# A change to a kernel

A Trainium2 kernel in raw Bass. Each change is traced through the code before it is run; then its result is given, and at the end why.

## The inputs

From the reference program:

~~~python
D_MODEL = 1024
BATCH = 1
SEQ = 1024
DEPTH = 1
DEC_BATCH = 8
DEC_SEQ = 4
PAST_LEN = 8192
PAGE_SIZE = 128
HEAD_DIM = 128
MIX_WIDTH = D_MODEL // 2
N_HEADS = MIX_WIDTH // HEAD_DIM
N_BRANCH = 3
CONV_W = 4
D_FF = 4 * D_MODEL
CHUNK = 64
EPS = 1e-6
_SPLIT_SIZES = [MIX_WIDTH] * 4 + [N_HEADS] * 2 \
    + [MIX_WIDTH] * 4 + [N_HEADS] * 2 \
    + [MIX_WIDTH] * 4 \
    + [D_MODEL] * N_BRANCH
IN_COLS = sum(_SPLIT_SIZES)
kernel_name = "hybrid_mlstm_gdn_hgrn2_decode_step"
_drawn_inputs = setup_inputs
def setup_inputs(seed: int = 0) -> dict:
    key = jax.random.key(seed)
    ks = iter(jax.random.split(key, 32))
    def nrm(shape, s):
        return jax.random.normal(next(ks), shape, jnp.float32) * s
    W, H, Dh, D = MIX_WIDTH, N_HEADS, HEAD_DIM, D_MODEL
    dt = jnp.exp(jax.random.uniform(next(ks), (DEPTH, H), jnp.float32, math.log(1e-3), math.log(1e-1)))
    inp = {}
    inp['x_prompt'] = nrm((BATCH, SEQ, D), 1.0)
    inp['x_sample'] = nrm((DEC_BATCH, DEC_SEQ, D), 1.0)
    inp['state_mlstm_C'] = nrm((DEPTH, DEC_BATCH, H, Dh, Dh), 0.3)
    inp['state_mlstm_n'] = nrm((DEPTH, DEC_BATCH, H, Dh), 0.3)
    inp['state_mlstm_m'] = nrm((DEPTH, DEC_BATCH, H), 1.0)
    inp['state_gdn_S'] = nrm((DEPTH, DEC_BATCH, H, Dh, Dh), 0.3)
    inp['state_gdn_conv'] = nrm((DEPTH, DEC_BATCH, CONV_W - 1, 3 * W), 1.0)
    inp['state_hgrn_S'] = nrm((DEPTH, DEC_BATCH, H, Dh, Dh), 0.5)
    inp['norm1_w'] = 1.0 + nrm((DEPTH, D), 0.1)
    inp['w_in'] = nrm((DEPTH, D, IN_COLS), D ** -0.5)
    inp['ml_i_bias'] = nrm((DEPTH, H), 0.1)
    inp['ml_f_bias'] = jnp.linspace(3.0, 6.0, H, dtype=jnp.float32) + nrm((DEPTH, H), 0.1)
    inp['ml_norm_w'] = 1.0 + nrm((DEPTH, W), 0.1)
    inp['gd_conv_w'] = nrm((DEPTH, CONV_W, 3 * W), 0.5)
    inp['gd_A_log'] = jnp.log(jax.random.uniform(next(ks), (DEPTH, H), jnp.float32, 1.0, 16.0))
    inp['gd_dt_bias'] = dt + jnp.log(-jnp.expm1(-dt))
    inp['gd_norm_w'] = 1.0 + nrm((DEPTH, Dh), 0.1)
    inp['hg_lb_logits'] = nrm((DEPTH, W), 0.5)
    inp['hg_norm_w'] = 1.0 + nrm((DEPTH, W), 0.1)
    inp['w_branch'] = nrm((DEPTH, N_BRANCH, W, D), W ** -0.5)
    inp['w_out'] = nrm((DEPTH, D, D), D ** -0.5)
    inp['norm2_w'] = 1.0 + nrm((DEPTH, D), 0.1)
    inp['w_up'] = nrm((DEPTH, D, D_FF), D ** -0.5)
    inp['w_down'] = nrm((DEPTH, D_FF, D), 0.5 * D_FF ** -0.5)
    inp['final_norm_w'] = 1.0 + nrm((D,), 0.1)
    return inp
def setup_inputs(seed=0):
    import zlib
    import numpy as np
    out = dict(_drawn_inputs(seed))
    spreads = {}
    factors = {}
    for name, (base, spread) in spreads.items():
        noise = np.random.default_rng([zlib.crc32(name.encode()), seed]).standard_normal(out[name].shape)
        drawn = base * np.exp(spread * noise) if base else spread * noise
        out[name] = __import__('jax').numpy.asarray(drawn.astype(out[name].dtype))
    for name, factor in factors.items():
        out[name] = (out[name] * factor).astype(out[name].dtype)
    return out
~~~

## The kernel

This version passes the check below. Parts that the changes do not touch are left out, as marked.

~~~python
import math
from collections import namedtuple
from contextlib import ExitStack
import numpy as np
import concourse.bass as bass
from concourse import mybir
ALU = mybir.AluOpType
ACT = mybir.ActivationFunctionType
F32 = mybir.dt.float32
F32R = mybir.dt.float32r
P = 128
D_MODEL = 1024
SEQ = 1024
DEC_BATCH = 8
DEC_SEQ = 4
NS = DEC_BATCH * DEC_SEQ
T = SEQ + NS
# ... lines 18 to 22 left out
D_FF = 4 * D_MODEL
EPS = 1e-6
KT = D_MODEL // P
CH = 128
NCH = SEQ // CH
RP = H * NCH
TG = 3
GN = T // TG
NPIECE = 3
# ... lines 32 to 44 left out
OUT0 = MERGE0 + 24
FFN0 = OUT0 + KT
FB = 8
FT = D_FF // P // FB
# ... lines 49 to 54 left out
PC_N1, PC_N2, PC_NF, PC_MLN, PC_GDN, PC_HGN, PC_LB, PC_CONV = 0, 8, 16, 24, 28, 29, 33, 37
PC_ALL = PC_CONV + CONV_W * 12
CC_ID, CC_ONE, CC_NEGP, CC_NEGS, CC_LEV, CC_SEGP, CC_SEGS, CC_IND = 0, 128, 256, 384, 416, 1312, 1824, 1952
# ... lines 58 to 61 left out
def lin(const, step, i):
    return i * step + const
class Steps:
    def __init__(self, sem, names, credit=0):
        self.sem, self.names, self.credit, self.at = sem, names, credit, 0
    def step(self, name):
        assert self.names[self.at % len(self.names)] == name, (name, self.names[self.at % len(self.names)])
        self.at += 1
        return self.sem, 1
    def after(self, name, n=0, ahead=0):
        return self.sem, lin(self.names.index(name) + 1 + self.credit + len(self.names) * ahead, len(self.names), n)
    def all_of(self, n):
        return self.sem, lin(self.credit, len(self.names), n)
class Tile:
    def __init__(self, base, step=0, i=0):
        self.base, self.stride, self.i = base, step, i
    def next(self, k=1):
        return Tile(self.base + k, self.stride, self.i)
    @property
    def slot(self):
        return self.base % 2
    def number(self, times=1, plus=0):
        return lin(self.base * times + plus, self.stride * times, self.i)
    def uses(self, plus=0):
        return lin(self.base // 2 + plus, self.stride // 2, self.i)
    def bank(self, g):
        return (TG * self.base + g) % 2
    def bank_uses(self, g, plus=0):
        return lin((TG * self.base + g) // 2 + plus, TG * self.stride // 2, self.i)
def build(nc, xT, w_proj, w_half, w_full, par, con, rowpar, segrow, m0, conv0, st_ml, st_mn, st_gd, st_hg,
          yT, p_C, p_n, p_m, p_S, p_conv, p_H, s_C, s_n, s_m, s_S, s_conv, s_H):
    proj = nc.dram_tensor("proj", (NPROJ, P, T), F32, kind="Internal").ap()
# ... lines 94 to 96 left out
    yd = nc.dram_tensor("yd", (12, P, T), F32, kind="Internal").ap()
    with ExitStack() as ctx:
        def sb(name, shape, dt=F32):
# ... lines 100 to 106 stand in the diff
        cst = sb("cst", [P, CC_ALL])
        prm = sb("prm", [P, PC_ALL])
        tok = sb("tok", [P, 5, NCH + 1, H])
        tokc = sb("tokc", [P, 5, H])
        lbt = sb("lbt", [P, 7, H])
        ident, ones = cst[:, CC_ID:CC_ID + P], cst[:, CC_ONE:CC_ONE + P]
        arena_of = {}
        def arena(stack, name, shape, dt=F32):
# ... lines 115 to 125 stand in the diff
            r_row = arena(a, "r_row", [RP + H, 7, CH])
            r_tokens = arena(a, "r_tok", [RP + H, 3, CH])
            r_m = arena(a, "r_m", [RP + H, CH])
# ... lines 129 to 140 left out
            r_b = r_row[:, ROW_U:ROW_ELW + 1, :]
            r_tok = {TOK_W: r_tokens[:, 0, :], TOK_EWS: r_tokens[:, 1, :], TOK_KD: r_tokens[:, 2, :], TOK_BETA: r_row[:, ROW_BETA, :],
                     TOK_NG: r_in[:, 3, :]}
# ... lines 144 to 149 stand in the diff
            u_o = arena(a, "u_o", [P, 2, T])
# ... lines 151 to 156 stand in the diff
            g_k = arena(a, "g_k", [P, N4])
            g_lf = arena(a, "g_lf", [P, N4])
# ... lines 159 to 175 left out
            g_bks = [g_x[:, 0:N4], g_dq[:, N4:2 * N4]]
            g_rrs = [g_rl, g_m[:, N4 // 2:N4 // 2 + CH]]
# ... lines 178 to 183 stand in the diff
            d_lt = arena(a, "d_lt", [P, N4])
            d_tt = arena(a, "d_tt", [P, N4])
# ... lines 186 to 193 left out
            arena(a, "d_gap1", [P, 10 * T + 64 - 9728 - N4])
# ... lines 195 to 214 left out
            arena(a, "d_gap2", [P, STATES_AT - (10 * T + 64 + 14 * N4 + 8 + 13 * C4s + 24)])
            d_Ss = arena(a, "d_Ss", [P, DEC_BATCH, H, HD])
            sx_lt, sx_tt, sx_at, sx_t, sx_x, sx_zs, sx_mt = [arena(a, f"sx_{n}", [P, C4s]) for n in ("lt", "tt", "at", "t", "x", "zs", "mt")]
            sx_vn, sx_vb, sx_kd = [arena(a, f"sx_{n}", [P, N4]) for n in ("vn", "vb", "kd")]
            GdBufs = namedtuple("GdBufs", "qk v z ze pb bc de db lt tt at t x zs mt vn vb kd r tokc")
# ... lines 220 to 225 stand in the diff
            b_l = arena(a, "b_l", [P, NCH, H, 32])
            b_e = arena(a, "b_e", [P, NCH, H, 32])
            b_u = arena(a, "b_u", [P, 256])
            arena(a, "b_gap1", [P, 17800 - 12672 - 256])
# ... lines 230 to 242 stand in the diff
            mx_h = arena(a, "mx_h", [P, 4 * H * NS])
            mx_bc = arena(a, "mx_bc", [P, 3 * H * NS])
# ... lines 245 to 248 left out
            m_Ns = arena(a, "m_Ns", [P, DEC_BATCH, H])
            m_vx = arena(a, "m_vx", [NS, 2 * DEC_BATCH * HD])
# ... lines 251 to 256 stand in the diff
            e_a = arena(a, "e_a", [P, T])
            e_b = arena(a, "e_b", [P, T])
# ... lines 259 to 264 stand in the diff
        x_ld = [sem(f"x_ld{k}") for k in range(KT)]
        w_loaded = [sem(f"w_loaded{s}") for s in range(2)]
        w_hi_made, w_lo_made, groups_done = sem("w_hi_made"), sem("w_lo_made"), sem("groups_done")
        bank_free = [sem(f"bank_free{b}") for b in range(2)]
        evacuated = sem("evacuated")
        stage_stored = [sem(f"stage_stored{s}") for s in range(2)]
        def steps(name, names, credit=0):
            return Steps(sem(name), names.split(), credit)
        def load_w(sp, t, src, kt=KT):
            if not (isinstance(t.i, int) and t.base < 2):
                sp.wait_ge(w_lo_made, t.number(plus=-1))
            sp.dma_start(w_raw[:, t.slot, 0:kt * P], src).then_inc(w_loaded[t.slot], 16)
        def load_f(sp, t, src, kt=KT):
            buf, loaded, _ = raw(t)
            sp.wait_ge(w_lo_made, t.number(plus=-2))
            sp.dma_start(buf[:, 0:kt * P], src).then_inc(loaded, 16)
# ... lines 281 to 287 stand in the diff
                act.wait_ge(groups_done, t.number(TG, -TG))
            buf, loaded, value = raw(t)
            act.wait_ge(loaded, value)
            nc.scalar.activation(w_hi[t.slot][:, 0:kt, :], buf[:, 0:kt * P].rearrange("p (k m) -> p k m", m=P),
                                 ACT.Copy).then_inc(w_hi_made, 1)
        def make_lo(pool, t, kt=KT):
            pool.wait_ge(w_hi_made, t.number(plus=1))
            nc.gpsimd.tensor_tensor(w_lo[t.slot][:, 0:kt, :], raw(t)[0][:, 0:kt * P].rearrange("p (k m) -> p k m", m=P),
                                    w_hi[t.slot][:, 0:kt, :].bitcast(F32), ALU.subtract).then_inc(w_lo_made, 1)
        def dense(pe, t, g, third, kt=KT, src=None, before=None, pieces=NPIECE):
            hi, lo = src or (xn_hi, xn_lo)
            b = t.bank(g)
            ks = range(kt) if third is None else range(kt * third // pieces, kt * (third + 1) // pieces)
            if ks[0] == 0:
                if g == 0:
                    pe.wait_ge(w_lo_made, t.number(plus=1))
                pe.wait_ge(bank_free[b], t.bank_uses(g, 1))
            cols = slice(g * GN, (g + 1) * GN)
            for k in ks:
                if before is not None:
                    before(g, k)
                last = None
                for n, (w, x) in enumerate(((w_hi, hi), (w_hi, lo), (w_lo, hi))):
                    last = nc.tensor.matmul(D[b][:, 0:GN], w[t.slot][:, k, :], x[:, k, cols],
                                            start=(k == 0 and n == 0), stop=(k == kt - 1 and n == 2))
                if k == kt - 1:
                    last.then_inc(groups_done, 1)
# ... lines 315 to 317 left out
        def evac_proj(act, t, g):
# ... lines 319 to 321 left out
            if g == 0 and not (isinstance(t.i, int) and t.base < 2):
                act.wait_ge(stage_stored[t.slot], lin(16 * stage_uses(t.base, t.slot), 8 * t.stride, t.i))
            act.wait_ge(groups_done, t.number(TG, g + 1))
            nc.scalar.activation(stage[:, t.slot, g * GN:(g + 1) * GN], D[t.bank(g)][:, 0:GN],
                                 ACT.Copy).then_inc(bank_free[t.bank(g)], 1)
            if g == TG - 1:
                act.wait_ge(bank_free[t.bank(2)], t.bank_uses(2, 2))
                act.wait_ge(bank_free[t.bank(1)], t.bank_uses(1, 2))
                at = GZ_TILE + 1 + t.base - LAST_Z if isinstance(t.i, int) and LAST_Z <= t.base < GD0 else t.number()
                act.dma_start(proj[at], stage[:, t.slot, :]).then_inc(stage_stored[t.slot], 16)
# ... lines 332 to 355 left out
        def evac_conv(act, t, g):
            c = t.base - CONV0
            buf = conv_in(c)
# ... lines 359 to 362 left out
            bank = D[t.bank(g)]
# ... lines 364 to 379 left out
        def conv_post(kind, eng, op, c):
# ... lines 381 to 383 left out
            def cols(g):
                return slice(g * GN, (g + 1) * GN)
# ... lines 386 to 569 left out
        class Filler:
# ... lines 571 to 581 left out
            def __call__(self):
                np_ = self.pieces
                total = self.n * TG * np_
# ... lines 585 to 644 left out
        def after_chunks(eng, n, of, out=None):
# ... lines 646 to 677 left out
        def hgrn_prep(kind, eng, n, ahead, part, sample):
# ... lines 679 to 780 left out
            if kind == "pool":
# ... lines 782 to 791 left out
                if part == 1:
# ... lines 793 to 803 left out
                    if sample:
                        g4 = "p (g c) -> p g c"
                        last = g_b[:, 0:C4].rearrange(g4, c=DEC_SEQ)[:, :, DEC_SEQ - 1:DEC_SEQ]
# ... lines 807 to 821 left out
        def hgrn(kind, eng, n, slot, sample, with_next=False):
# ... lines 823 to 1056 left out
        def rows(kind, eng, slot):
            last = CH - 1
# ... lines 1059 to 1070 left out
            if kind == "dve":
# ... lines 1072 to 1124 left out
                def ends(x):
# ... lines 1126 to 1254 left out
        def gdn(kind, eng, n, slot, sample, with_next=False, between=None):
# ... lines 1256 to 1633 left out
        def mlstm(kind, eng, n, slot, sample):
# ... lines 1635 to 1672 left out
            UB, ELW, EM = (hn(r_bc, k * C4) for k in range(3))
            if kind == "dve":
# ... lines 1675 to 1702 left out
                eng.tensor_tensor(tk(m_kt), tk(M[4]), tokc[0:N, TOK_EWS, :].unsqueeze(2).to_broadcast([N, H, HD]), ALU.mult).then_inc(*dve_.step("kt"))
# ... lines 1704 to 1717 left out
                if sample:
                    ends = r_bc[:, C4:2 * C4].rearrange("p (h b c) -> p b h c", b=DEC_BATCH, c=DEC_SEQ)[:, :, :, DEC_SEQ - 1]
# ... lines 1720 to 1727 left out
                else:
                    last = ELW[:, :, N - 1:N]
# ... lines 1730 to 1800 left out
            if kind == "pe":
# ... lines 1802 to 1848 left out
                else:
# ... lines 1850 to 1852 left out
                    for h in range(H):
                        i = eng.matmul(M[0][:, h:h + 1], tk(m_kt, h), ones[:, 0:1], start=True, stop=True)
# ... lines 1855 to 1857 left out
                i = eng.matmul(M[4][:, 0:C4], ones, m_sq[:, 0:C4], start=True, stop=True)
# ... lines 1859 to 1867 left out
                    slot()
        sums = " ".join(f"q{k}" for k in range(KT))
# ... lines 1870 to 1882 stand in the diff
                if kind == "act":
                    eng.wait_ge(*dve_.after(f"a{k - 2}"))
                    for g in range(TG):
                        cols = slice(g * GN, (g + 1) * GN)
                        ready(eng, k, (g,))
                        eng.activation(sqs[k % 2][:, cols], x[:, k, cols], ACT.Square).then_inc(*act_.step(f"q{k}{g}"))
                return
            if kind == "act":
                ready(eng, k)
                if k >= 2:
                    eng.wait_ge(*dve_.after(f"a{k - 2}"))
                eng.activation(sqs[k % 2], x[:, k, :], ACT.Square).then_inc(*act_.step(f"q{k}"))
            if kind == "dve":
                eng.wait_ge(*act_.after(f"q{k}"))
                if k == 0:
                    eng.tensor_copy(total, sqs[0]).then_inc(*dve_.step("a0"))
                else:
                    eng.wait_ge(*dve_.after(f"a{k - 1}"))
                    eng.tensor_tensor(total, total, sqs[k % 2], ALU.add).then_inc(*dve_.step(f"a{k}"))
        SQUARES = [(nsq[:, :], ntmp[:, :]), (stage[:, 0, :], stage[:, 1, :])]
        def first_sum(kind, eng, k):
            pair, (a, b) = k // 2, SQUARES[k // 2 % 2]
            if kind == "act":
                eng.wait_ge(x_ld[k], 16)
                if k >= 4:
                    eng.wait_ge(*nm_pe["1"].after(f"p{pair - 2}"))
                eng.activation((a, b)[k % 2], xin[:, k, :], ACT.Square).then_inc(*nm_act["1"].step(f"q{k}"))
            if kind == "dve" and k % 2:
                eng.wait_ge(*nm_act["1"].after(f"q{k}"))
                eng.tensor_tensor(a, a, b, ALU.add).then_inc(*nm_dve["1"].step(f"a{pair}"))
            if kind == "pe" and k % 2:
                eng.wait_ge(*nm_dve["1"].after(f"a{pair}"))
                for g in range(TG):
                    i = eng.matmul(M[g][:, 0:GN], ones, a[:, g * GN:(g + 1) * GN], start=k == 1, stop=k == KT - 1)
                    if k == KT - 1:
                        i.then_inc(*nm_pe["1"].step(f"s{g}"))
                if k < KT - 1:
                    i.then_inc(*nm_pe["1"].step(f"p{pair}"))
        LAG = 6
        PAIR = {(t, g): 2 * g + t for t in range(2) for g in range(TG)}
        def first_pair(kind, eng):
            banks = [[M[3], M[4], M[5]], [D[1], D[0], M[0]]]
            def evac(t, g):
                eng.wait_ge(groups_done, PAIR[t, g] + 1)
                b = Tile(t).bank(g)
                eng.activation(stage[:, t, g * GN:(g + 1) * GN], banks[t][g][:, 0:GN], ACT.Copy).then_inc(bank_free[b], 1)
            def store(t):
                eng.wait_ge(bank_free[0], 1 + 3)
                eng.wait_ge(bank_free[1], 1 + 2 + t)
                rows_ = 4 * H if t == ROWS_TILE else P
                eng.dma_start(proj[t, 0:rows_], stage[0:rows_, t, :]).then_inc(stage_stored[t], 16)
            if kind == "pe":
                for i in range(TG * KT + LAG):
                    for t, j in ((0, i), (1, i - LAG)):
# ... lines 1937 to 1948 left out
                        for n, (w, x) in enumerate(((w_hi, xn_hi), (w_hi, xn_lo), (w_lo, xn_hi))):
                            last = nc.tensor.matmul(banks[t][g][:, 0:GN], w[t][:, k, :], x[:, k, g * GN:(g + 1) * GN],
# ... lines 1951 to 1964 left out
        def norm_scale(kind, eng, which, x, total, rs, tmp, col, groups=range(TG)):
            act_, dve_, pe_ = nm_act[which], nm_dve[which], nm_pe[which]
            def cols(g):
                return slice(g * GN, (g + 1) * GN)
            def piece(i):
                return tmp[i % 2][:, cols(i // 2 % TG)]
            def root(g):
                eng.wait_ge(*pe_.after(f"s{g}"))
                eng.activation(rs[:, cols(g)], M[g][:, 0:GN], ACT.Ln, bias=EPS, scale=1.0 / D_MODEL).then_inc(*act_.step(f"l{g}"))
                eng.wait_ge(*act_.after(f"l{g}"))
                eng.activation(rs[:, cols(g)], rs[:, cols(g)], ACT.Exp, scale=-0.5).then_inc(*act_.step(f"r{g}"))
            if kind == "act":
                for g in range(1 if which == "1" else TG):
                    root(g)
                for i, (g, k) in enumerate(PIECES if which != "3" else ()):
                    if which == "1" and i in (4, 6):
                        root(i // 2 - 1)
                    eng.wait_ge(*dve_.after(f"s{i}"))
                    eng.activation(xn_hi[:, k, cols(g)], piece(i), ACT.Copy).then_inc(*act_.step(f"h{i}"))
            if kind == "dve" and which == "3":
                for g, k in PIECES:
                    if k == 0:
                        eng.wait_ge(*act_.after(f"r{g}"))
                    eng.scalar_tensor_tensor(x[:, k, cols(g)], x[:, k, cols(g)], prm[:, col + k:col + k + 1], rs[:, cols(g)], ALU.mult, ALU.mult).then_inc(*dve_.step(f"s{g}{k}"))
            elif kind == "dve":
                def low(i):
                    g, k = PIECES[i]
                    eng.wait_ge(*act_.after(f"h{i}"))
                    eng.tensor_tensor(xn_lo[:, k, cols(g)], piece(i), xn_hi[:, k, cols(g)].bitcast(F32), ALU.subtract).then_inc(*dve_.step(f"l{i}"))
                for i, (g, k) in enumerate(PIECES):
# ... lines 1995 to 1998 left out
                    eng.scalar_tensor_tensor(piece(i), x[:, k, cols(g)], prm[:, col + k:col + k + 1], rs[:, cols(g)], ALU.mult, ALU.mult).then_inc(*dve_.step(f"s{i}"))
# ... lines 2000 to 2002 left out
            if kind == "pe" and which == "3":
                eng.wait_ge(*dve_.after(f"a{KT - 2}"))
                for g in groups:
# ... lines 2006 to 2021 stand in the diff
        gate_sig, merged = sem("gate_sig"), sem("merged")
        mg_hi, mg_lo = sem("mg_hi"), sem("mg_lo")
        f_relu, f_sq, f_hi, f_lo, f_acc = sem("f_relu"), sem("f_sq"), sem("f_hi"), sem("f_lo"), sem("f_acc")
# ... lines 2025 to 2027 left out
        ybuf = [e_a[:, :], e_b[:, :]] + [e_3[:, k, :] for k in range(3)]
        def split_y(kind, eng, j):
            b, k, buf = ORDER[j // 4], j % 4, j % 5
            if kind == "sp":
# ... lines 2032 to 2037 left out
                if j >= 5:
                    eng.wait_ge(y_low, j - 4)
                eng.dma_start(ybuf[buf], yd[4 * b + k]).then_inc(y_ld[buf], 16)
            if kind == ("dve" if j < 4 else "act"):
                if j == 4 or j == 8:
                    eng.wait_ge(groups_done, TG * (NPROJ if j == 4 else MERGE0 + KT))
                eng.wait_ge(y_ld[buf], 16 * (j // 5 + 1))
                if j < 4:
                    eng.tensor_copy(Y_AT[b][0][:, k, :], ybuf[buf]).then_inc(y_high, 1)
                else:
                    eng.activation(Y_AT[b][0][:, k, :], ybuf[buf], ACT.Copy).then_inc(y_high, 1)
            if kind == "dve":
                eng.wait_ge(y_high, j + 1)
                eng.tensor_tensor(Y_AT[b][1][:, k, :], ybuf[buf], Y_AT[b][0][:, k, :].bitcast(F32), ALU.subtract).then_inc(y_low, 1)
        def split_merged(kind, eng, d):
            if kind == "act":
                eng.wait_ge(groups_done, TG * (MERGE0 + 16))
                eng.wait_ge(merged, TG * (16 + d + 1))
                eng.activation(xn_hi[:, d, :], acc[:, d, :], ACT.Copy).then_inc(mg_hi, 1)
            if kind == "dve":
                eng.wait_ge(mg_hi, d + 1)
                eng.tensor_tensor(xn_lo[:, d, :], acc[:, d, :], xn_hi[:, d, :].bitcast(F32), ALU.subtract).then_inc(mg_lo, 1)
        def merge_all(kind, eng):
# ... lines 2061 to 2064 left out
            for j0 in range(0, 24, 2):
# ... lines 2066 to 2076 left out
                if kind == "pe" and j0 % KT == 0:
                    eng.wait_ge(y_low, 4 * (j0 // KT + 1))
# ... lines 2079 to 2086 left out
        def merge_pair(kind, eng, j0, i=0, next_kt=4):
            nb = j0 // KT
            b = ORDER[nb]
            for s in range(2):
# ... lines 2091 to 2093 left out
                if kind == "gates":
                    if j0:
                        eng.wait_ge(merged, lin(TG * (j0 + s - 1), 2 * TG, i))
                    eng.dma_start(stage[:, s, :], proj[lin(GATE_TILE + KT * b + j0 % KT + s, 2, i)], ).then_inc(gate_ld[s], 16)
                if kind == "act":
                    make_hi(eng, t.next(), next_kt if s == 1 else 4)
                    eng.wait_ge(gate_ld[s], lin(16 * (j0 // 2 + 1), 16, i))
                    eng.activation(stage[:, s, :], stage[:, s, :], ACT.Sigmoid).then_inc(gate_sig, 1)
                if kind == "pool":
                    make_lo(eng, t.next(), next_kt if s == 1 else 4)
                if kind == "pe":
                    for g in range(TG):
                        dense(eng, t, g, None, 4, Y_AT[b])
                if kind == "dve":
                    eng.wait_ge(gate_sig, lin(j0 + s + 1, 2, i))
                    for g in range(TG):
                        cols = slice(g * GN, (g + 1) * GN)
                        eng.wait_ge(groups_done, t.number(TG, g + 1))
                        if nb == 0:
                            if j0 + s + g == 0:
                                eng.wait_ge(states_out, 16 * 3)
                            eng.tensor_tensor(acc[:, j0 % KT + s, cols], D[t.bank(g)][:, 0:GN], stage[:, s, cols], ALU.mult).then_inc(bank_free[t.bank(g)], 1)
                            eng.wait_ge(bank_free[t.bank(g)], t.bank_uses(g, 2))
                            eng.sem_inc(merged, 1)
                            continue
                        eng.tensor_tensor(e_c[:, cols], D[t.bank(g)][:, 0:GN], stage[:, s, cols], ALU.mult).then_inc(bank_free[t.bank(g)], 1)
                        eng.wait_ge(bank_free[t.bank(g)], t.bank_uses(g, 2))
                        if j0 + s + g:
                            eng.wait_ge(merged, lin(TG * (j0 + s) + g, 2 * TG, i))
                        a = acc[:, bass.ds(d, 1), cols].squeeze(1)
                        eng.tensor_tensor(a, a, e_c[:, cols], ALU.add).then_inc(merged, 1)
        def read_out(eng, t, groups=range(TG)):
            for g in groups:
                eng.wait_ge(bank_free[t.bank(g)], t.bank_uses(g, 2))
# ... lines 2128 to 2141 stand in the diff
            if kind == "pe":
# ... lines 2143 to 2158 stand in the diff
                more = not (last and m == FT + KT - 1)
                blk_groups = TG * FT
                if kind == "sp":
                    if m < FT:
                        load_f(eng, t, w_full[lin(KT + m, FT, i)])
                    else:
                        load_f(eng, t, w_half[lin(24 + m - FT, KT, i)], FT)
                if kind == "pool" and more:
                    make_lo(eng, t.next(), nkt)
                if kind == "act" and more:
                    make_hi(eng, t.next(), nkt)
# ... lines 2170 to 2212 stand in the diff
            return x.rearrange("b h k v -> k (b h) v")
        def flat_bh(x):
# ... lines 2215 to 2227 left out
        def mix_program(kind, eng):
# ... lines 2229 to 2235 left out
            for name, mixer, first, slots, slots_s, tiles_s in mixers:
# ... lines 2237 to 2302 left out
        def _(sp):
# ... lines 2304 to 2395 left out
            out(of_state(s_C), flat_bh(m_Cs), states_out)
            stored_all(sp, NPROJ)
# ... lines 2398 to 2405 stand in the diff
                if k % 2:
                    cols = slice(g * GN, (g + 1) * GN)
                    sp.wait_ge(*nm_dve["3"].after(f"s{g}{k}"))
                    sp.dma_start(yT[k - 1:k + 1, :, cols].rearrange("k p t -> p k t"), acc[:, k - 1:k + 1, cols]).then_inc(y_st, 16)
            sp.wait_ge(y_st, 16 * TG * KT // 2)
        @block.gpsimd
        def _(pool):
# ... lines 2413 to 2426 left out
            with pool.Fori(0, FB - 1) as i:
                ffn_block("pool", pool, i, False)
            ffn_block("pool", pool, FB - 1, True)
        @block.scalar
        def _(act):
            for b in range(2):
                act.sem_inc(bank_free[b], 1)
            act.preload_act_table_set("natural_log_exp_and_others")
            act.wait_ge(*lb_dve.after("d"))
            act.activation(lbt[:, 1, :], lbt[:, 0, :], ACT.Exp).then_inc(*lb_act.step("e"))
            act.wait_ge(*lb_dve.after("om"))
            act.activation(lbt[:, 6, :], lbt[:, 5, :], ACT.Ln).then_inc(*lb_act.step("ln"))
            for k in range(KT):
                if k == KT - 2:
                    make_hi(act, Tile(0))
                first_sum("act", act, k)
            make_hi(act, Tile(1))
            norm_scale("act", act, "1", xin, stage[:, 0, :], nrs[:, :], (nsq[:, :], ntmp[:, :]), PC_N1)
            mix_program("act", act)
            merge_all("act", act)
# ... lines 2447 to 2457 stand in the diff
            logits = prm[:, PC_LB:PC_LB + H]
            dve.tensor_tensor(lbt[:, 0, :], logits, logits, ALU.subtract).then_inc(*lb_dve.step("d"))
# ... lines 2460 to 2464 left out
            dve.tensor_tensor(lbt[:, 4, :], lbt[:, 3, :], lbt[:, 3, :], ALU.subtract).then_inc(*lb_dve.step("lb"))
# ... lines 2466 to 2471 left out
            norm_scale("dve", dve, "1", xin, stage[:, 0, :], nrs[:, :], (nsq[:, :], ntmp[:, :]), PC_N1)
            mix_program("dve", dve)
# ... lines 2474 to 2485 stand in the diff
            for k in range(KT):
                first_sum("pe", pe, k)
            mix_program("pe", pe)
# ... lines 2489 to 2499 stand in the diff
    c = np.zeros((P, CC_ALL), np.float32)
    c[:, CC_ID:CC_ID + P] = s == t
# ... lines 2502 to 2586 left out
~~~

## The check

Each version is built for the chip and then run in the instruction-level simulator with its race detector on. The run must end, and the outputs must be finite and agree with the reference within bounds. A version can fail by a data race, a semaphore race, a deadlock, NaN or inf, wrong values, a read of memory that it has not written, or a refusal by the build. The simulator fills memory that was never written with NaN and refuses most reads of bytes that still belong to an earlier tile.

## Change 1, to the kernel above

~~~diff
--- before.py
+++ after.py
@@ -100,7 +100,6 @@
             return ctx.enter_context(nc.sbuf_tensor(name, shape, dt))
         def sem(name):
             return ctx.enter_context(nc.semaphore(name))
-        xn_hi, xn_lo = sb("xn_hi", [P, KT, T], F32R), sb("xn_lo", [P, KT, T], F32R)
         w_raw = sb("w_raw", [P, 2, KT * P])
         w_hi, w_lo = [sb(f"w_hi{s}", [P, KT, P], F32R) for s in range(2)], [sb(f"w_lo{s}", [P, KT, P], F32R) for s in range(2)]
         stage = sb("stage", [P, 2, T])
@@ -115,11 +114,13 @@
             arena_of[name] = stack.enter_context(nc.sbuf_tensor(name, shape, dt))
             return arena_of[name]
         with ExitStack() as a:
+            xn_hi, xn_lo = arena(a, "xn_hi", [P, KT, T], F32R), arena(a, "xn_lo", [P, KT, T], F32R)
             xin = arena(a, "xin", [P, KT, T])
             nsq = arena(a, "nsq", [P, T])
             ntmp = arena(a, "ntmp", [P, T])
             nrs = arena(a, "nrs", [P, T])
         with ExitStack() as a:
+            arena(a, "xn_gap1", [P, 2 * KT * T])
             arena(a, "r_gap", [P, 13184])
             r_in = arena(a, "r_in", [RP + H, 4, CH])
             r_a = arena(a, "r_a", [RP + H, 3, CH])
@@ -144,6 +145,7 @@
         N4 = H * CH
         STATES_AT = 19712
         with ExitStack() as a:
+            arena(a, "xn_gap2", [P, 2 * KT * T])
             u_x = arena(a, "u_x", [P, 2, CONV_LEN])
             arena(a, "u_gap", [P, 4 * T - 2 * CONV_LEN])
             u_e = arena(a, "u_e", [P, 2, CONV_LEN])
@@ -151,6 +153,7 @@
             u_q = arena(a, "u_q", [P, T])
             u_r = arena(a, "u_r", [P, T])
         with ExitStack() as a:
+            arena(a, "xn_gap3", [P, 2 * KT * T])
             g_x = arena(a, "g_x", [P, 3 * N4])
             g_sg = arena(a, "g_sg", [P, 3 * N4])
             g_sl = arena(a, "g_sl", [P, 2 * N4])
@@ -178,6 +181,7 @@
             g_long = [[g_lg[:, m * N4:(m + 1) * N4] for m in range(6)],
                       [g_x[:, 0:N4], g_sg[:, N4 // 4:N4], g_k, g_lf, g_b, g_x[:, N4:2 * N4]]]
         with ExitStack() as a:
+            arena(a, "xn_gap4", [P, 2 * KT * T])
             d_mt = arena(a, "d_mt", [P, 2 * N4])
             d_at = arena(a, "d_at", [P, N4])
             arena(a, "d_gap0", [P, 4 * N4])
@@ -220,6 +224,7 @@
             gd_bufs = [GdBufs(d_qk, d_v, d_z, d_ze, d_pb, d_bc, d_de, d_db, d_lt, d_tt, d_at, d_t, d_x, d_zs, d_mt, d_lt, d_vb, d_kd, d_r, tokc),
                        GdBufs(sx_qk, sx_v, sx_z, sx_ze, sx_pb, sx_bc, sx_de, sx_db, sx_lt, sx_tt, sx_at, sx_t, sx_x, sx_zs, sx_mt, sx_vn, sx_vb, sx_kd, sx_r, sx_tokc)]
         with ExitStack() as a:
+            arena(a, "xn_gap5", [P, 2 * KT * T])
             arena(a, "b_gap", [P, 2 * CONV_LEN])
             b_t = arena(a, "b_t", [P, 32, 32])
             arena(a, "b_gap0", [P, 10624 - 2 * CONV_LEN - 1024])
@@ -230,13 +235,16 @@
             b_tt = arena(a, "b_tt", [P, 32, 32])
             b_a = arena(a, "b_a", [P, 32, 32])
         with ExitStack() as a:
+            arena(a, "xn_gap6", [P, 2 * KT * T])
             arena(a, "t_gap", [P, 27648 - 2 * N4 - 32])
             d_t0 = arena(a, "d_t0", [P, N4])
             d_tt0 = arena(a, "d_tt0", [P, N4])
         with ExitStack() as a:
+            arena(a, "xn_gap7", [P, 2 * KT * T])
             arena(a, "dx_gap", [P, 15104])
             d_vx = arena(a, "d_vx", [P, 2 * DEC_BATCH * HD])
         with ExitStack() as a:
+            arena(a, "xn_gap8", [P, 2 * KT * T])
             m_ks, m_e, m_pt, m_so, m_gw, m_qw, m_vt, m_kt, m_dn, m_rd, m_h, m_sq, m_y, m_C, m_qn = [
                 arena(a, f"m_{n}", [P, N4]) for n in ("ks", "e", "pt", "so", "gw", "qw", "vt", "kt", "dn", "rd", "h", "sq", "y", "C", "qn")]
             m_in = arena(a, "m_in", [P, 4 * N4])
@@ -251,6 +259,7 @@
             arena(a, "m_gap2", [P, STATES_AT - 17200])
             m_Cs = arena(a, "m_Cs", [P, DEC_BATCH, H, HD])
         with ExitStack() as a:
+            arena(a, "xn_gap9", [P, 2 * KT * T])
             acc = arena(a, "acc", [P, KT, T])
             y_hi = arena(a, "y_hi", [P, 4, T], F32R)
             y_lo = arena(a, "y_lo", [P, 4, T], F32R)
@@ -259,6 +268,20 @@
             e_c = arena(a, "e_c", [P, T])
             arena(a, "e_gap", [P, STATES_AT + DEC_BATCH * H * HD - 19 * T])
             e_3 = arena(a, "e_3", [P, 3, T])
+        with ExitStack() as a:
+            h_hi = arena(a, "h_hi", [P, FT, T], F32R)
+            h_lo = arena(a, "h_lo", [P, FT, T], F32R)
+            FU = [arena(a, f"f_u{n}", [P, T]) for n in range(2)]
+            FV = [arena(a, f"f_v{n}", [P, T]) for n in range(2)]
+            SQ3 = [arena(a, f"f_q{n}", [P, T])[:, :] for n in range(2)]
+            SUM3 = arena(a, "f_sum", [P, T])[:, :]
+            RS2 = arena(a, "f_rs", [P, T])[:, :]
+            arena(a, "z_gap", [P, KT, T])
+            z_hi = arena(a, "z_hi", [P, KT, T], F32R)
+            z_lo = arena(a, "z_lo", [P, KT, T], F32R)
+            z_sum = arena(a, "z_sum", [P, T])
+            f_w = arena(a, "f_w", [P, KT * P])
+        RS3 = stage[:, 0, :]
         D = [ctx.enter_context(nc.psum_tensor(f"D{i}", [P, 512], F32)) for i in range(2)]
         M = [ctx.enter_context(nc.psum_tensor(f"M{i}", [P, 512], F32)) for i in range(6)]
         const_ld, masks_ld = sem("const_ld"), sem("masks_ld")
@@ -281,7 +304,8 @@
         def raw(t):
             if t.base >= FFN0:
                 s, use = (t.base - FFN0) % 3, (t.base - FFN0) // 3
-                return e_3[:, s, 0:KT * P], f_loaded[s], lin(16 * (use + 1), 16 * t.stride // 3, t.i)
+                buf = f_w[:, :] if s == 0 else w_raw[:, (FFN0 + s + 1) % 2, :]
+                return buf, f_loaded[s], lin(16 * (use + 1), 16 * t.stride // 3, t.i)
             return w_raw[:, t.slot, :], w_loaded[t.slot], lin(16 * (t.base // 2 + 1), 8 * t.stride, t.i)
         def make_hi(act, t, kt=KT):
             if not (isinstance(t.i, int) and t.base < 2):
@@ -1870,13 +1894,13 @@
         ends = " ".join(f"q{k}" for k in range(KT - 1)) + " " + " ".join(f"q{KT - 1}{g}" for g in range(TG))
         roots = " ".join(f"l{g} r{g}" for g in range(TG))
         PIECES = [(g, k) for g in range(TG) for k in range(KT)]
-        nm_act = {w: steps(f"nm{w}_act", f"{ends if w == '3' else sums} {roots}" + ("" if w == "3" else " " + " ".join(f"h{i}" for i in range(TG * KT)))) for w in "23"}
+        nm_act = {w: steps(f"nm{w}_act", f"{ends if w == '3' else sums} {roots}" + ("" if w == "3" else " " + " ".join(f"h{i}" for i in range(TG * KT)))) for w in "3"}
         hi_of = [f"h{i}" for i in range(TG * KT)]
         nm_act["1"] = steps("nm_first", f"{sums} l0 r0 " + " ".join(hi_of[0:4]) + " l1 r1 " + " ".join(hi_of[4:6]) + " l2 r2 " + " ".join(hi_of[6:]))
         lows = "s0 " + " ".join(f"s{i + 1} l{i}" for i in range(TG * KT - 1)) + f" l{TG * KT - 1}"
         nm_dve = {w: steps(f"nm{w}_dve", " ".join(f"a{k}" for k in range(KT // 2 if w == "1" else KT - (w == "3"))) + " "
-                           + (" ".join(f"s{g}{k}" for g, k in PIECES) if w == "3" else lows)) for w in "123"}
-        nm_pe = {w: steps(f"nm{w}_pe", ("" if w != "1" else " ".join(f"p{k}" for k in range(KT // 2 - 1)) + " ") + " ".join(f"s{g}" for g in range(TG))) for w in "123"}
+                           + (" ".join(f"s{g}{k}" for g, k in PIECES) if w == "3" else lows)) for w in "13"}
+        nm_pe = {w: steps(f"nm{w}_pe", ("" if w != "1" else " ".join(f"p{k}" for k in range(KT // 2 - 1)) + " ") + " ".join(f"s{g}" for g in range(TG))) for w in "13"}
         def norm_sum(kind, eng, which, x, sqs, total, k, ready=None):
             act_, dve_ = nm_act[which], nm_dve[which]
             if which == "3" and k == KT - 1:
@@ -2006,16 +2030,57 @@
                     eng.matmul(M[g][:, 0:GN], ones, total[:, cols(g)], start=True, stop=False)
                     eng.wait_ge(*act_.after(f"q{KT - 1}{g}"))
                     eng.matmul(M[g][:, 0:GN], ones, tmp[1][:, cols(g)], start=False, stop=True).then_inc(*pe_.step(f"s{g}"))
-            elif kind == "pe":
-                eng.wait_ge(*dve_.after(f"a{KT - 1}"))
-                for g in range(TG):
-                    eng.matmul(M[g][:, 0:GN], ones, total[:, cols(g)], start=True, stop=True).then_inc(*pe_.step(f"s{g}"))
-        def normed(which, g):
-            return nm_dve[which].after(f"l{(g + 1) * KT - 1}")
+        n2_act = steps("n2_act", " ".join(f"q{k} h{k}" for k in range(KT - 1)) + " " + " ".join(f"h7{g} q7{g}" for g in range(TG)) + f" {roots}")
+        n2_dve = steps("n2_dve", " ".join(f"a{k} z{k}" for k in range(KT - 1)) + " " + " ".join(f"z7{g} a7{g}" for g in range(TG)))
+        n2_pe = steps("n2_pe", " ".join(f"s{g}" for g in range(TG)))
+        def up_input(kind, eng, k):
+            w2, sq = prm[:, PC_N2 + k:PC_N2 + k + 1], stage[:, k % 2, :]
+            if kind == "act":
+                read_out(eng, Tile(OUT0 + k), (1, 2))
+                if k >= 2:
+                    eng.wait_ge(*n2_dve.after(f"a{k - 2}"))
+                eng.activation(sq, acc[:, k, :], ACT.Square).then_inc(*n2_act.step(f"q{k}"))
+                eng.activation(z_hi[:, k, :], acc[:, k, :], ACT.Copy, scale=w2).then_inc(*n2_act.step(f"h{k}"))
+            if kind == "dve":
+                eng.wait_ge(*n2_act.after(f"q{k}"))
+                if k == 0:
+                    eng.tensor_copy(z_sum[:, :], sq).then_inc(*n2_dve.step("a0"))
+                else:
+                    eng.wait_ge(*n2_dve.after(f"a{k - 1}"))
+                    eng.tensor_tensor(z_sum[:, :], z_sum[:, :], sq, ALU.add).then_inc(*n2_dve.step(f"a{k}"))
+                eng.wait_ge(*n2_act.after(f"h{k}"))
+                eng.scalar_tensor_tensor(z_lo[:, k, :], acc[:, k, :], w2, z_hi[:, k, :].bitcast(F32), ALU.mult, ALU.subtract).then_inc(*n2_dve.step(f"z{k}"))
+        def up_input_end(kind, eng, g):
+            k, cols = KT - 1, slice(g * GN, (g + 1) * GN)
+            w2, sq = prm[:, PC_N2 + k:PC_N2 + k + 1], stage[:, k % 2, cols]
+            if kind == "act":
+                read_out(eng, Tile(OUT0 + k), (g,))
+                eng.activation(z_hi[:, k, cols], acc[:, k, cols], ACT.Copy, scale=w2).then_inc(*n2_act.step(f"h7{g}"))
+                if g == 0:
+                    eng.wait_ge(*n2_dve.after(f"a{k - 2}"))
+                eng.activation(sq, acc[:, k, cols], ACT.Square).then_inc(*n2_act.step(f"q7{g}"))
+            if kind == "dve":
+                eng.wait_ge(*n2_act.after(f"h7{g}"))
+                eng.scalar_tensor_tensor(z_lo[:, k, cols], acc[:, k, cols], w2, z_hi[:, k, cols].bitcast(F32), ALU.mult, ALU.subtract).then_inc(*n2_dve.step(f"z7{g}"))
+                eng.wait_ge(*n2_act.after(f"q7{g}"))
+                if g == 0:
+                    eng.wait_ge(*n2_dve.after(f"a{k - 1}"))
+                eng.tensor_tensor(z_sum[:, cols], z_sum[:, cols], sq, ALU.add).then_inc(*n2_dve.step(f"a7{g}"))
+        def up_scale(kind, eng):
+            for g in range(TG):
+                cols = slice(g * GN, (g + 1) * GN)
+                if kind == "pe":
+                    eng.wait_ge(*n2_dve.after(f"a7{g}"))
+                    eng.matmul(M[g][:, 0:GN], ones, z_sum[:, cols], start=True, stop=True).then_inc(*n2_pe.step(f"s{g}"))
+                if kind == "act":
+                    eng.wait_ge(*n2_pe.after(f"s{g}"))
+                    eng.activation(RS2[:, cols], M[g][:, 0:GN], ACT.Ln, bias=EPS, scale=1.0 / D_MODEL).then_inc(*n2_act.step(f"l{g}"))
+                    eng.wait_ge(*n2_act.after(f"l{g}"))
+                    eng.activation(RS2[:, cols], RS2[:, cols], ACT.Exp, scale=-0.5).then_inc(*n2_act.step(f"r{g}"))
         ORDER = [HG, GD, ML]
         Y_AT = {HG: (y_hi[:, :, :], y_lo[:, :, :]), GD: (xn_hi[:, 0:4, :], xn_lo[:, 0:4, :]), ML: (y_hi[:, :, :], y_lo[:, :, :])}
         y_ld = [sem(f"y_ld{s}") for s in range(5)]
-        resid_ld = [sem(f"resid_ld{s}") for s in range(3)]
+        resid_ld = [sem(f"resid_ld{d}") for d in range(KT)]
         f_loaded = [sem(f"f_loaded{s}") for s in range(3)]
         y_high, y_low = sem("y_high"), sem("y_low")
         gate_ld = [sem(f"gate_ld{s}") for s in range(2)]
@@ -2128,14 +2193,11 @@
         def out_proj(kind, eng, d):
             t = Tile(OUT0 + d)
             if kind == "sp":
-                if d >= 3:
-                    read_out(eng, Tile(OUT0 + d - 3), (1, 2))
-                else:
-                    eng.wait_ge(y_low, 12)
-                eng.dma_start(e_3[:, d % 3, :], xT[d]).then_inc(resid_ld[d % 3], 16)
+                eng.wait_ge(mg_lo, d + 1)
+                eng.dma_start(acc[:, d, :], xT[d]).then_inc(resid_ld[d], 16)
                 if d + 2 < KT:
                     load_w(eng, Tile(OUT0 + d + 2), w_full[d + 2])
-            if kind == "act" and d < KT - 1:
+            if kind == "act":
                 make_hi(eng, t.next())
             if kind == "pool":
                 make_lo(eng, t.next())
@@ -2143,16 +2205,21 @@
                 for g in range(TG):
                     dense(eng, t, g, None, before=(lambda g, k: eng.wait_ge(mg_lo, k + 1)) if d == 0 else None)
             if kind == "dve":
-                eng.wait_ge(resid_ld[d % 3], 16 * (d // 3 + 1))
+                eng.wait_ge(resid_ld[d], 16)
                 for g in range(TG):
                     cols = slice(g * GN, (g + 1) * GN)
                     eng.wait_ge(groups_done, t.number(TG, g + 1))
-                    eng.tensor_tensor(acc[:, d, cols], D[t.bank(g)][:, 0:GN], e_3[:, d % 3, cols], ALU.add).then_inc(bank_free[t.bank(g)], 1)
-            for k in ([d - 1] if 0 < d else []) + ([d] if d == KT - 1 else []):
-                norm_sum(kind, eng, "2", acc, (e_a[:, :], e_b[:, :]), e_c[:, :], k, lambda e, k: read_out(e, Tile(OUT0 + k), (1, 2)))
+                    eng.tensor_tensor(acc[:, d, cols], D[t.bank(g)][:, 0:GN], acc[:, d, cols], ALU.add).then_inc(bank_free[t.bank(g)], 1)
+                    if d == KT - 1:
+                        if g == 0:
+                            up_input(kind, eng, d - 1)
+                        up_input_end(kind, eng, g)
+            if 0 < d and not (kind == "dve" and d == KT - 1):
+                up_input(kind, eng, d - 1)
             if kind == "act" and d == KT - 1:
-                make_hi(eng, t.next())
-        def ffn_block(kind, eng, i, last):
+                for g in range(TG):
+                    up_input_end(kind, eng, g)
+        def ffn_block(kind, eng, i, last, first=False):
             for m in range(FT + KT):
                 t = Tile(FFN0 + m, FT + KT, i) if not isinstance(i, int) else Tile(FFN0 + m + (FT + KT) * i)
                 kt, nkt = (KT, KT if m < FT - 1 else FT) if m < FT else (FT, FT if m < FT + KT - 1 else KT)
@@ -2170,43 +2237,44 @@
                 if kind == "pe":
                     for g in range(TG):
                         if m == 0:
-                            eng.wait_ge(*normed("2", g))
+                            eng.wait_ge(*n2_dve.after(f"z7{g}"))
                         if m == FT:
                             eng.wait_ge(f_lo, lin(blk_groups - TG + g + 3, blk_groups, i))
                         if g == TG - 1 and not more:
-                            norm_scale("pe", eng, "3", acc, e_c[:, :], None, (e_a[:, :], e_b[:, :]), PC_NF, (0,))
-                        dense(eng, t, g, None, kt, None if m < FT else (y_hi, y_lo))
-                if m == 0 and kind == "act":
-                    eng.wait_ge(*normed("2", TG - 1))
+                            norm_scale("pe", eng, "3", acc, SUM3, None, SQ3, PC_NF, (0,))
+                        dense(eng, t, g, None, kt, (z_hi, z_lo) if m < FT else (h_hi, h_lo))
+                        if first and m == g == 0:
+                            up_scale("pe", eng)
                 if m < FT and kind in ("act", "dve"):
                     for g in range(TG):
                         cols = slice(g * GN, (g + 1) * GN)
                         c = TG * m + g
-                        u, v = (e_a, e_b) if c % 2 == 0 else (e_c, stage[:, 0, :])
-                        u, v = u[:, cols], v[:, cols]
+                        u, v = FU[c % 2][:, cols], FV[c % 2][:, cols]
                         if kind == "act":
                             eng.wait_ge(f_lo, lin(c + 1, blk_groups, i))
-                            eng.wait_ge(groups_done, t.number(TG, g + 1))
-                            eng.activation(u, D[t.bank(g)][:, 0:GN], ACT.Relu).then_inc(bank_free[t.bank(g)], 1)
                             eng.wait_ge(bank_free[t.bank(g)], t.bank_uses(g, 2))
                             eng.activation(v, u, ACT.Square).then_inc(f_sq, 1)
                             eng.wait_ge(f_sq, lin(c + 1, blk_groups, i))
-                            eng.activation(y_hi[:, m, cols], v, ACT.Copy).then_inc(f_hi, 1)
+                            eng.activation(h_hi[:, m, cols], v, ACT.Copy).then_inc(f_hi, 1)
                         else:
+                            if m == 0:
+                                eng.wait_ge(*n2_act.after(f"r{g}"))
+                            eng.wait_ge(groups_done, t.number(TG, g + 1))
+                            eng.scalar_tensor_tensor(u, D[t.bank(g)][:, 0:GN], 0.0, RS2[:, cols], ALU.max, ALU.mult).then_inc(bank_free[t.bank(g)], 1)
                             eng.wait_ge(f_hi, lin(c + 1, blk_groups, i))
-                            eng.tensor_tensor(y_lo[:, m, cols], v, y_hi[:, m, cols].bitcast(F32), ALU.subtract).then_inc(f_lo, 1)
+                            eng.tensor_tensor(h_lo[:, m, cols], v, h_hi[:, m, cols].bitcast(F32), ALU.subtract).then_inc(f_lo, 1)
                 if m >= FT and kind == "dve":
                     for g in range(TG):
                         cols = slice(g * GN, (g + 1) * GN)
                         eng.wait_ge(groups_done, t.number(TG, g + 1))
                         eng.tensor_tensor(acc[:, m - FT, cols], acc[:, m - FT, cols], D[t.bank(g)][:, 0:GN], ALU.add).then_inc(bank_free[t.bank(g)], 1)
                         if g == 0 and not more:
-                            norm_sum(kind, eng, "3", acc, (e_a[:, :], e_b[:, :]), e_c[:, :], KT - 2)
+                            norm_sum(kind, eng, "3", acc, SQ3, SUM3, KT - 2)
                 if last and m >= FT and (kind == "act" or kind == "dve" and more):
                     if m == FT and kind == "act":
                         eng.wait_ge(f_lo, 2 + TG * FT * FB)
                     for k in ([m - FT - 1] if m > FT else []) + ([KT - 1] if m == FT + KT - 1 else []):
-                        norm_sum(kind, eng, "3", acc, (e_a[:, :], e_b[:, :]), e_c[:, :], k,
+                        norm_sum(kind, eng, "3", acc, SQ3, SUM3, k,
                                  lambda e, k, of=(1, 2): read_out(e, Tile(FFN0 + FT + k + (FT + KT) * i), of))
         ready, n_out = sem("ready"), sem("n_out")
         def of_state(x):
@@ -2398,8 +2466,6 @@
             merge_all("sp", sp)
             for d in range(KT):
                 out_proj("sp", sp, d)
-            for d in range(KT - 3, KT):
-                read_out(sp, Tile(OUT0 + d), (1, 2))
             with sp.Fori(0, FB) as i:
                 ffn_block("sp", sp, i, False)
             for g, k in PIECES:
@@ -2447,11 +2513,11 @@
             act.preload_act_table_set("natural_log_exp_and_others")
             for d in range(KT):
                 out_proj("act", act, d)
-            norm_scale("act", act, "2", acc, e_c[:, :], stage[:, 0, :], (e_a[:, :], e_b[:, :]), PC_N2)
+            up_scale("act", act)
             with act.Fori(0, FB - 1) as i:
                 ffn_block("act", act, i, False)
             ffn_block("act", act, FB - 1, True)
-            norm_scale("act", act, "3", acc, e_c[:, :], stage[:, 0, :], None, PC_NF)
+            norm_scale("act", act, "3", acc, SUM3, RS3, None, PC_NF)
         @block.vector
         def _(dve):
             dve.wait_ge(const_ld, 32)
@@ -2474,12 +2540,11 @@
             merge_all("dve", dve)
             for d in range(KT):
                 out_proj("dve", dve, d)
-            norm_scale("dve", dve, "2", acc, e_c[:, :], stage[:, 0, :], (e_a[:, :], e_b[:, :]), PC_N2)
             dve.sem_inc(f_lo, 2)
             with dve.Fori(0, FB - 1) as i:
                 ffn_block("dve", dve, i, False)
             ffn_block("dve", dve, FB - 1, True)
-            norm_scale("dve", dve, "3", acc, e_c[:, :], stage[:, 0, :], None, PC_NF)
+            norm_scale("dve", dve, "3", acc, SUM3, RS3, None, PC_NF)
         @block.tensor
         def _(pe):
             pe.wait_ge(const_ld, 32)
@@ -2489,11 +2554,11 @@
             merge_all("pe", pe)
             for d in range(KT):
                 out_proj("pe", pe, d)
-            norm_scale("pe", pe, "2", acc, e_c[:, :], None, None, PC_N2)
-            with pe.Fori(0, FB - 1) as i:
+            ffn_block("pe", pe, 0, False, True)
+            with pe.Fori(1, FB - 1) as i:
                 ffn_block("pe", pe, i, False)
             ffn_block("pe", pe, FB - 1, True)
-            norm_scale("pe", pe, "3", acc, e_c[:, :], None, (e_a[:, :], e_b[:, :]), PC_NF, (1, 2))
+            norm_scale("pe", pe, "3", acc, SUM3, None, SQ3, PC_NF, (1, 2))
 def constants():
     s, t = np.arange(P)[:, None], np.arange(P)[None, :]
     seq = np.arange(NS) // DEC_SEQ
~~~

### Trace

1. The diff in order.
 - `xn_hi`, `xn_lo` leave the fixed allocations and head the arena. Nine `xn_gap` tensors of `2*KT*T` keep them reserved.
 - A new arena adds `h_hi/h_lo`, `FU/FV`, `SQ3`, `SUM3`, `RS2`, `z_gap`, `z_hi/z_lo`, `z_sum` and `f_w`. `RS3` is `stage[:,0,:]`.
 - `raw` takes FFN weights from `f_w` and `w_raw`.
 - The norm "2" steps go; `n2_act/n2_dve/n2_pe`, `up_input`, `up_input_end` and `up_scale` come.
 - `resid_ld` grows from 3 to 8, and the residual lands in `acc`.
 - `out_proj` and `ffn_block` are reworked: Relu moves from ScalarE to VectorE with the RS2 multiply. PE peels block 0.
 - SP loses its final `read_out` waits.

2. Space. T=1056, so xn takes 16896 words. The `t_gap` arena ends at 16896+27648=44544 words. The new arena is 41T+1024 = 43296+1024 = 44320 words. Before, xn (16896) sat outside a 27648-word arena, the same sum, so the peak does not grow.

3. Does `acc` still name the bytes that `z_gap` reserves? `acc` follows `xn_gap9` at 16T. The new arena holds 4T+4T+2T+2T+2T+T+T = 16T before `z_gap`. Both span 16T to 24T, so no FFN buffer covers `acc`.

4. Overlaps with live data. `z_hi` (24T..32T) covers `y_hi/y_lo`, which PE reads in the merge. ScalarE writes `z_hi[0]` only after `read_out(Tile(OUT0), (1,2))`: VectorE has evacuated OUT0, whose matmuls follow all merge matmuls, and the Trainium skill's TensorE page states that matmuls complete in program order. `z_lo` (33792..42240) covers e_a, e_b, e_c, m_Cs (36608..40704) and part of e_3. m_Cs is being stored by DMA, but VectorE waited `states_out, 48` before its first merge write. The ybuf reads precede `y_low`, on which PE depended. These are ordered.

5. `f_w` (43296..44320) covers part of `e_3[2]` (42816..43872) and the end of the t arena. Does SP overwrite it early, now that its read_outs are gone? `load_f` for FFN0 waits `w_lo_made >= FFN0-2`, so tile FFN0-3 is made; its `make_hi` waited for groups through OUT0+3, and PE had passed every `y_low` wait. Old readers are finished.

6. `w_raw` reuse. s=1 gives slot FFN0%2, last held by OUT0+6; FFN0+1's load waits `w_lo_made >= FFN0-1`, which is OUT0+6 made. s=2 gives the slot of OUT0+7, and FFN0+2 waits `>= FFN0`. FFN0+3 returns to `f_w` and waits `>= FFN0+1`. Stride 12 is divisible by 3, so slots repeat in the loop and counts rise 64 per pass. Closed exactly.

7. Residual DMA. SP waits `mg_lo >= d+1` before writing `acc[:,d]`. That increment is VectorE's read of `acc[:,d]`, itself after ScalarE's `mg_hi`. VectorE waits `resid_ld[d] >= 16`, one DMA per semaphore. Weight loading of OUT0+2 now follows `mg_lo >= 1`; that needs only merge tiles and no OUT0+2, so it makes no cycle.

8. Step names. ScalarE issues q0 h0 … q6 h6, then h70 q70 h71 q71 h72 q72, then l0 r0 l1 r1 l2 r2, as listed. VectorE at d=1..6 issues a(d-1), z(d-1). At d=7, g=0 it issues a6 z6 z70 a70, then z71 a71, z72 a72. The exclusion `not (kind == "dve" and d == KT - 1)` avoids a second a6. The order asserts hold.

9. Deadlock at d=7. VectorE after g=0 waits q6. ScalarE first runs `make_hi(FFN0)`, needing groups through OUT0+6 and f_loaded[0]. SP reaches that load on mg_lo and w_lo_made FFN0-2. Then read_out of OUT0+6 is met, and q6 needs a4. Next h70 needs only the g=0 bank, whose count `bank_uses(0,2)` is one credit plus that evacuation. q70 needs a5. VectorE then passes h70 and q70. The chain ends.

10. `stage` squares: q(k) waits a(k-2), freeing stage[k%2]; q70 waits a5 for stage[1]. The merge's gate reads lie before VectorE's OUT0 evacuation. Read-after-write on VectorE: z(k) reads `acc` after h(k), which followed ScalarE's bank_free wait; z_sum waits a(k-1), and a70 waits a6 for all later columns. Complete.

11. First FFN block on PE: waits z70, runs dense g0, then up_scale waits a70, a71, a72 and writes M[0..2]. Before it, bank_free for FFN0 g0 needs OUT0+7 g1 evacuated, which VectorE does without needing that dense. ScalarE writes RS2 (15T, old xn_lo) after s0, so all out-projection reads are over. VectorE waits r{g} in block 0. `Fori(1, FB-1)` carries i=1..6, then FB-1 last: eight blocks.

12. FFN hazards. Block c: VectorE writes FU[c%2] and increments bank_free; ScalarE waits `bank_uses(g,2)`, squares to FV, then copies to h_hi. VectorE waits f_hi c+1 before moving on, so FU at c+2 is free. FV reuse: `f_lo >= c+1` with credit 2 means subtractions 0..c-2 are done. h_hi rewrites in the next block follow groups_done of a later PE group. The m==FT wait is 12+g, ten subtractions at g=0, covering c=9. Both bank_free users are now on VectorE.

13. Operands and values. `scalar_tensor_tensor` takes D from PSUM and RS2 from SBUF, one PSUM tensor, output in SBUF: allowed. ScalarE Copy with a [P,1] scale fits the skill's scale operand description, though the builder's treatment of Copy is unseen. The root is positive, so max(x,0)*rs equals relu of the normalised value; splitting w2*x as high and low keeps the relative precision.

14. Norm 3: SQ3, SUM3 and RS3 are written after `f_lo` reached its final count or after FFN tiles, and stage has no other user then. The removed pe branch of `norm_scale` served only "2", since `first_sum` provides "1". No printed call to `normed` or nm "2" remains. Semaphores grow by five; the total cannot be formed.

15. No fault survives. The riskiest access is ScalarE's and VectorE's writing of z_hi/z_lo over y_hi, y_lo and m_Cs, closed by `read_out(eng, Tile(OUT0 + k), (1, 2))` and the `states_out` wait. Remaining doubt lies with left-out lines and the builder. The forecast is a pass.

Verdict before the run: it passes the check (chance of passing: 84 in 100).

### Result

The version passed the check. It also gave the right result on a Trainium2 chip.

## Why change 1 passed

A near version failed with a data race:

~~~text
RaceCondition: Single-core race (core 0)
WRITE(w_raw) without proper synchronization with prior op WRITE(w_raw) that updates w_loaded0 to 848, but this WRITE only waited on w_loaded0 >= 832. Both are SDMA packets (numbered per (queue, engine) ring, over the whole run, in the order their producers registered them): prior is packets on HWDGE queue of SP (qSPDynamicHW) engines 0,1,2,3,4,5,6,7,8,9,10,11,12,13,14,15 (#450 on engine 0); current is packets on HWDGE queue of SP (qSPDynamicHW) engines 0,1,2,3,4,5,6,7,8,9,10,11,12,13,14,15 (#454 on engine 0): same ring (engine 0), but no packet from #450 up to (not including) #454 carries DMB  [cut]
[cut]
~~~

From that version to this one:

~~~diff
--- before.py
+++ after.py
@@ -305,5 +305,5 @@
             if t.base >= FFN0:
                 s, use = (t.base - FFN0) % 3, (t.base - FFN0) // 3
-                buf = f_w[:, :] if s == 0 else w_raw[:, (FFN0 + s) % 2, :]
+                buf = f_w[:, :] if s == 0 else w_raw[:, (FFN0 + s + 1) % 2, :]
                 return buf, f_loaded[s], lin(16 * (use + 1), 16 * t.stride // 3, t.i)
             return w_raw[:, t.slot, :], w_loaded[t.slot], lin(16 * (t.base // 2 + 1), 8 * t.stride, t.i)
~~~

The tightest place is the raw weight buffer handed from the output projection to the FFN. `load_f` waits `t.number(plus=-2)`, so the load of FFN0+1 waits for `w_lo_made >= FFN0-1`. That shows that `make_lo`, the last reader, has finished with OUT0+6, but says nothing of OUT0+7. The line `(FFN0 + s + 1) % 2` gives s=1 the slot `FFN0 % 2`, which OUT0+6 held. It gives s=2 the other slot, and FFN0+2 waits for `w_lo_made >= FFN0`, which covers OUT0+7.

The near version's `(FFN0 + s) % 2` swaps the two. The message fits this: 848 = 16·53, so the prior write to slot 0 is tile 104, which makes OUT0+7 = 104 and FFN0 = 105. Tile 106 then goes to slot 106 % 2 = 0 after waiting only for 104 completed splits, that is, through tile 103. Tile 104's load may still be in flight. The pair of tiles is inferred from the counts; the message names only the writes and values.

The rule comes from the code's counters, and the message confirms it: a slot's wait must cover that slot's last occupant. The Trainium skill's DMA page adds that two DMAs on one queue are not ordered without a completion wait, so sharing SP's queue gives no protection.

The trace in hindsight. The forecast was right. Step 6 decided it: it paired s=1 with OUT0+6 and s=2 with OUT0+7, and matched each to its wait, which is exactly what the near version breaks. It did not try the opposite parity, but its counts hold.

Step 2 is false where it says "ends at 16896+27648=44544 words": `t_gap` is `27648 - 2 * N4 - 32` and two N4 tensors follow, so the arena ends at 16896+27616 = 44512. The new arena's 44320 still fits below it.

Step 13 left the builder's treatment of Copy with a `[P,1]` scale open, and step 15 left omitted lines and the builder open. The accepted build and the correct outputs settle these for this version, on the simulator and on the chip.

To carry over. When a change moves a weight ring onto buffers that another ring used, work out for each first load which tile last held that slot, and check that the load's wait count covers that tile's last reader.
